# A change to a kernel

A Trainium2 kernel in Tile. Each change is traced through the code before it is run; then its result is given, and at the end why.

## The inputs

From the reference program:

~~~python
D_MODEL = 1024
BATCH = 1
SEQ = 512
DEPTH = 1
M_HEADS = 4
M_V_DIM = 128
M_QK_DIM = 64
M_CHUNK = 64
A_HEADS = 8
A_HEAD_DIM = 64
WINDOWS = (128, 512, 2048)
DILATIONS = (1, 4, 16)
ROT_DIM = A_HEAD_DIM // 4
ROPE_THETA = 500000.0
MIX_WIDTH = M_HEADS * M_V_DIM + A_HEADS * A_HEAD_DIM
IN_SPLITS = (M_HEADS * M_QK_DIM, M_HEADS * M_QK_DIM, M_HEADS * M_V_DIM, M_HEADS * M_V_DIM,
             4 * M_HEADS, A_HEADS * A_HEAD_DIM, A_HEADS * A_HEAD_DIM, A_HEADS * A_HEAD_DIM)
IN_COLS = sum(IN_SPLITS)
D_FF = 2816
N_MOD = 9
HALF_STEP = 0.5
EPS = 1e-6
NEG_INF = -1e30
kernel_name = 'hybrid_mlstm_dilated_attn_macaron_adaln'
_drawn_inputs = setup_inputs
def setup_inputs(seed: int = 0) -> dict:
    key = jax.random.key(seed)
    ks = jax.random.split(key, 20)
    f32 = jnp.float32
    def nrm(k, shape, scale):
        return jax.random.normal(k, shape, f32) * scale
    gate_bias = (nrm(ks[9], (DEPTH, 4, M_HEADS), 0.1)
                 + jnp.array([0.0, 1.0, 0.0, 1.0], f32)[None, :, None]
                 * jnp.linspace(3.0, 6.0, M_HEADS, dtype=f32)[None, None, :])
    return {
        'x': nrm(ks[0], (BATCH, SEQ, D_MODEL), 1.0),
        'c': nrm(ks[1], (BATCH, D_MODEL), 1.0),
        'w_ada': nrm(ks[2], (DEPTH, D_MODEL, N_MOD * D_MODEL), 0.5 * D_MODEL ** -0.5),
        'b_ada': nrm(ks[3], (DEPTH, N_MOD * D_MODEL), 0.02),
        'g_ffn1': 1.0 + nrm(ks[4], (DEPTH, D_MODEL), 0.02),
        'w_gu1': nrm(ks[5], (DEPTH, D_MODEL, 2 * D_FF), D_MODEL ** -0.5),
        'w_down1': nrm(ks[6], (DEPTH, D_FF, D_MODEL), D_FF ** -0.5),
        'g_mix': 1.0 + nrm(ks[7], (DEPTH, D_MODEL), 0.02),
        'w_in': nrm(ks[8], (DEPTH, D_MODEL, IN_COLS), D_MODEL ** -0.5),
        'gate_bias': gate_bias,
        'g_q': 1.0 + nrm(ks[10], (DEPTH, A_HEAD_DIM), 0.02),
        'g_k': 1.0 + nrm(ks[11], (DEPTH, A_HEAD_DIM), 0.02),
        'g_mh': 1.0 + nrm(ks[12], (DEPTH, M_HEADS * M_V_DIM), 0.02),
        'w_out': nrm(ks[13], (DEPTH, MIX_WIDTH, D_MODEL), MIX_WIDTH ** -0.5),
        'g_ffn2': 1.0 + nrm(ks[14], (DEPTH, D_MODEL), 0.02),
        'w_gu2': nrm(ks[15], (DEPTH, D_MODEL, 2 * D_FF), D_MODEL ** -0.5),
        'w_down2': nrm(ks[16], (DEPTH, D_FF, D_MODEL), D_FF ** -0.5),
        'g_final': 1.0 + nrm(ks[17], (DEPTH, D_MODEL), 0.02),
    }
def setup_inputs(seed=0):
    import zlib
    import numpy as np
    out = dict(_drawn_inputs(seed))
    spreads = {}
    factors = {'b_ada': 2.734,
     'g_ffn1': 8.0,
     'g_mix': 8.0,
     'g_q': 8.0,
     'g_k': 8.0,
     'g_mh': 64.0,
     'g_ffn2': 23.037,
     'g_final': 8.246}
    for name, (base, spread) in spreads.items():
        noise = np.random.default_rng([zlib.crc32(name.encode()), seed]).standard_normal(out[name].shape)
        drawn = base * np.exp(spread * noise) if base else spread * noise
        out[name] = __import__('jax').numpy.asarray(drawn.astype(out[name].dtype))
    for name, factor in factors.items():
        out[name] = (out[name] * factor).astype(out[name].dtype)
    return out
~~~

## The kernel

This version passes the check below. Parts that the changes do not touch are left out, as marked.

~~~python
import math
from contextlib import ExitStack
import concourse.bass as bass
from concourse import mybir
from concourse._compat import with_exitstack
from concourse.masks import make_identity
F32 = mybir.dt.float32
F32R = mybir.dt.float32r
BF16 = mybir.dt.bfloat16
AF = mybir.ActivationFunctionType
ALU = mybir.AluOpType
AX = mybir.AxisListType
P = 128
S = 512
D = 1024
KT = D // P
NT = S // P
DFF = 2816
NF = DFF // P
NFIRST = (3, 2)
MH = 4
DK = 64
DV = 128
AH = 8
HD = 64
EPS = 1e-6
BIG = 1e30
GROWS = 100
GR = 36
DOWN_CHUNKS = (((0, 6), (6, 11)), ((11, 17), (17, 22)))
NPOOL = (1, 3)
HALF = NF // 2
LAST_CHUNKS = ((11, 15), (15, 19), (19, 22))
@with_exitstack
def layer(ctx: ExitStack, tc, t: dict, out):
    nc = tc.nc
    PSUM = bass.MemoryType.PSUM
    const = ctx.enter_context(tc.tile_pool(name="const", bufs=1))
    wpool = ctx.enter_context(tc.tile_pool(name="wpool", bufs=1))
    act = ctx.enter_context(tc.tile_pool(name="act", bufs=1))
    banks = ctx.enter_context(ExitStack())
    psum = []
    def share_banks(**tags):
        banks.close()
        pool = banks.enter_context(tc.tile_pool(name="psum", bufs=1, space=PSUM))
        psum[:] = [pool, tags]
    def ps(tag):
        pool, tags = psum
        return pool.tile([P, S], F32, tag=f"ps_{tag}", bufs=tags[tag], name="ps")
    share_banks(a=4, b=2, c=2)
    zeros = const.tile([P, P], BF16, name="zeros")
    nc.vector.memset(zeros, 0.0)
    zeros_s = zeros[:, None, :].to_broadcast([P, NT, P])
    for _ in range(6):
        nc.tensor.matmul(ps("b"), zeros, zeros_s, start=True, stop=True)
    def open_bank(o):
        n = o.shape[1]
        nc.tensor.matmul(o, zeros, zeros_s[:, :n // P] if n >= P else zeros[:, :n], start=True, stop=False)
    early = ExitStack()
    ep = early.enter_context(tc.tile_pool(name="early", bufs=1))
    crow = ep.tile([1, D], F32, name="crow")
    nc.sync.dma_start(crow, t["c"])
    csb = ep.tile([P, D], F32, name="csb")
    xt = []
    for k in range(KT):
        xk = act.tile([P, S], F32, tag="x", bufs=KT, name=f"x{k}")
        nc.sync.dma_start(xk, t["xT"][k])
        xt.append(xk)
    vecs = const.tile([P, t["vecs"].shape[1]], F32, name="vecs")
    nc.scalar.dma_start(vecs, t["vecs"])
    bada = vecs[:, 0:72]
    g_ffn1, g_mix, g_ffn2, g_final = (vecs[:, 72 + 8 * i:80 + 8 * i] for i in range(4))
    g_mh = vecs[:, 104:108]
    gbias = vecs[:, 108:109]
    gqk_raw = vecs[:, 109:111]
    ident = const.tile([P, P], F32, name="ident")
    make_identity(nc, ident)
    ones = const.tile([P, P], F32, name="ones")
    nc.vector.memset(ones, 1.0)
    epsc = const.tile([P, 1], F32, name="epsc")
    nc.vector.memset(epsc, EPS)
    dummy = const.tile([P, 1], F32, name="dummy")
    nc.scalar.activation(dummy, epsc, AF.Silu)
    for i in range(2):
        cb = ps("a")
        nc.tensor.matmul(cb, ones[0:1, :], crow[:, i * S:(i + 1) * S], start=True, stop=True)
        nc.scalar.activation(csb[:, i * S:(i + 1) * S], cb, AF.Silu)
    mods = const.tile([P, 72], F32, name="mods")
    def ada(j):
        w = ep.tile([P, D], F32, tag="ada", bufs=3, name="w_ada")
        nc.sync.dma_start(w, t["w_ada"][j])
        junk = ep.tile([P, D], BF16, tag="junk", bufs=1, name="junk")
        nc.vector.scalar_tensor_tensor(junk, w, 1.0, csb, op0=ALU.mult, op1=ALU.mult,
                                       accum_out=mods[:, j:j + 1])
    def split_load(src, cols, raw_dma=None):
        raw = wpool.tile([P, 1024], F32, tag="raw", bufs=4, name="raw")
        (raw_dma or nc.sync).dma_start(raw[:, :cols], src)
        hi = wpool.tile([P, 1024], F32R, tag="hi", bufs=3, name="hi")
        nc.scalar.activation(hi[:, :cols], raw[:, :cols], AF.Copy)
        lo = wpool.tile([P, 1024], F32R, tag="lo", bufs=3, name="lo")
        nc.vector.tensor_sub(lo[:, :cols], raw[:, :cols], hi[:, :cols].bitcast(F32))
        return hi, lo
    def mm3(o, lh, ll, rh, rl, start, stop):
        nc.tensor.matmul(o, lh, rh, start=start, stop=False)
        nc.tensor.matmul(o, ll, rh, start=False, stop=False)
        nc.tensor.matmul(o, lh, rl, start=False, stop=stop)
    WHOLE = slice(0, S)
    HALVES = (slice(0, S // 2), slice(S // 2, S))
    norms = {}
    def norm_add(key, k, xk, cols=WHOLE):
        n = norms.setdefault(key, {})
        if k == 0:
            n["acc"] = act.tile([P, S], F32, tag="sqacc", bufs=1, name="sqacc")
        sq = n["acc"] if k == 0 else act.tile([P, S], F32, tag="sq", bufs=2, name="sq")
        if k == KT - 1:
            n[cols.start] = sq
        nc.scalar.activation(sq[:, cols], xk[:, cols], AF.Square)
        if 0 < k < KT - 1:
            nc.vector.tensor_add(n["acc"][:, cols], n["acc"][:, cols], sq[:, cols])
    def norm_rstd(key, cols, tag):
        st = norms[key]
        blocks = range(cols.start // P, cols.stop // P)
        nb = len(blocks)
        sums = ps(tag)[:, :nb]
        open_bank(sums)
        for last, src in enumerate((st["acc"], st[cols.start])):
            for i, blk in enumerate(blocks):
                nc.tensor.matmul(sums[:, i:i + 1], src[:, blk * P:(blk + 1) * P], ones[:, 0:1],
                                 start=False, stop=bool(last) and i == nb - 1)
        return rstd_from(sums, cols, tag)
    def rstd_from(sums, cols, tag):
        nb = (cols.stop - cols.start) // P
        small = act.tile([P, 2, NT], F32, tag="rs", bufs=2, name="rs")
        nc.scalar.activation(small[:, 0, :nb], sums, AF.Sqrt, bias=epsc, scale=1.0 / D)
        nc.vector.reciprocal(small[:, 1, :nb], small[:, 0, :nb])
        diag = act.tile([P, NT * P], F32, tag="tn", bufs=2, name="diag")[:, cols]
        for i in range(nb):
            nc.vector.tensor_scalar(diag[:, i * P:(i + 1) * P], ident, small[:, 1, i:i + 1], None, op0=ALU.mult)
        rb = ps(tag)[:, :nb * P]
        nc.tensor.matmul(rb, ones, diag, start=True, stop=True)
        return rb
    def preload(func, after):
        nc.scalar.activation(dummy, after[:, 0:1], func, scale=0.0, bias=epsc)
    def coefs(g, j_sh, j_sc, ks):
        co = coef_tiles[j_sc]
        for k0, k1 in ks:
            nc.vector.scalar_tensor_tensor(co[:, 0, k0:k1], mods[:, j_sc * 8 + k0:j_sc * 8 + k1], 1.0,
                                           bada[:, j_sc * 8 + k0:j_sc * 8 + k1], op0=ALU.add, op1=ALU.add)
            nc.vector.tensor_mul(co[:, 0, k0:k1], co[:, 0, k0:k1], g[:, k0:k1])
            nc.vector.tensor_add(co[:, 1, k0:k1], mods[:, j_sh * 8 + k0:j_sh * 8 + k1],
                                 bada[:, j_sh * 8 + k0:j_sh * 8 + k1])
    coef_tiles = {j: const.tile([P, 2, KT], F32, name=f"coef{j}") for j in (1, 4, 7)}
    gate_tiles = {j: const.tile([P, KT], F32, name=f"gate{j}") for j in (2, 5, 8)}
    def gate_coef(j, half):
        g = gate_tiles[j]
        nc.vector.tensor_add(g, mods[:, j * 8:j * 8 + 8], bada[:, j * 8:j * 8 + 8])
        if half:
            nc.vector.tensor_scalar(g, g, 0.5, None, op0=ALU.mult)
    def modulated(k, j_sc, parts, into=None, offload=False):
        co = coef_tiles[j_sc]
        sc, sh = co[:, 0, k:k + 1], co[:, 1, k:k + 1]
        if into is None:
            into = (act.tile([P, S], F32R, tag="hh", bufs=KT, name="hh"),
                    act.tile([P, S], F32R, tag="hl", bufs=KT, name="hl"))
        hh, hl = into
        for c, rb in parts:
            tn = act.tile([P, S], F32, tag="tn", bufs=2, name="tn")
            nc.vector.tensor_mul(tn[:, c], xt[k][:, c], rb)
            nc.scalar.activation(hh[:, c], tn[:, c], AF.Identity, bias=sh, scale=sc)
            hf = act.tile([P, S], F32, tag="hf", bufs=2, name="hf")
# ... lines 171 to 176 left out
    class Entry:
        def __init__(self, key, j_sc, n_first):
            self.key, self.j_sc, self.n_first = key, j_sc, n_first
            self.hs = [None] * KT
            self.rb = act.tile([P, S], F32, tag="rbs", bufs=1, name="rbs")
        def start(self, cols):
            half = norm_rstd(self.key, cols, "c")
            for k in range(self.n_first):
                self.hs[k] = modulated(k, self.j_sc, [(cols, half)], self.hs[k])
            nc.scalar.activation(self.rb[:, cols], half, AF.Copy)
        def run(self, block):
            for cols in HALVES:
                for k in range(self.n_first):
                    block(k, self.hs[k], cols)
            for k in range(self.n_first, KT):
                self.hs[k] = modulated(k, self.j_sc, [(WHOLE, self.rb)])
                block(k, self.hs[k], WHOLE)
            return self.hs
    def ffn(n, first, fill, j_sc, j_gt, norm_key, before_last, after_half):
# ... lines 196 to 198 left out
        with tc.tile_pool(name=f"ffn{n}", bufs=1) as fp:
            ah, al = [], []
            def swiglu(pg, pu):
                sg = fp.tile([P, S], F32, tag="sg", bufs=2, name="sg")
                nc.scalar.activation(sg, pg, AF.Silu)
                af = fp.tile([P, S], F32, tag="af", bufs=2, name="af")
                nc.vector.tensor_mul(af, sg, pu)
                h = fp.tile([P, S], F32R, tag="ah", bufs=HALF + 1, name="ah")
                nc.scalar.activation(h, af, AF.Copy)
                lo = fp.tile([P, S], F32R, tag="al", bufs=HALF + 1, name="al")
                nc.vector.tensor_sub(lo, af, h.bitcast(F32))
                ah.append(h)
                al.append(lo)
                return sg
# ... lines 213 to 217 left out
            def block(k, h, cols):
                if k % per == 0 and k // per not in wts:
                    wts[k // per] = split_load(wa[k // per], 256 * nf * per)
                hi, lo = wts[k // per]
                for i in range(2 * nf):
                    c = slice((k % per) * 256 * nf + i * P, (k % per) * 256 * nf + (i + 1) * P)
                    mm3(acc[i][:, cols], hi[:, c], lo[:, c], h[0][:, cols], h[1][:, cols],
                        n == 1 and k == 0, k == KT - 1)
# ... lines 226 to 279 left out
    ssum = act.tile([P, 1, NT], F32, tag="ssum", bufs=1, name="ssum")
    sq1 = act.tile([P, S], F32, tag="sqacc", bufs=1, name="sqacc")
    last = act.tile([P, S], F32, tag="hl", bufs=KT, name="sq")
    for k in range(KT):
        sq = sq1 if k == 0 else last if k == KT - 1 else act.tile([P, S], F32, tag="hl", bufs=KT, name="sq")
# ... lines 285 to 296 left out
    def first1(block):
        hs = []
        for k in range(KT):
            ada(8 + k)
            ada(k)
            coefs(g_ffn1, 0, 1, [(k, k + 1)])
            hs.append(modulated(k, 1, [(WHOLE, rb1)], offload=True))
            block(k, hs[k], WHOLE)
        return hs
    slots = 2 * KT + NF - NFIRST[0] - 4
# ... lines 307 to 310 left out
    def do_fill1(i):
        for j in fill1.get(i, []):
            ada(j)
    def before_mixer():
        coefs(g_mix, 3, 4, [(0, KT)])
        gate_coef(5, False)
# ... lines 317 to 319 left out
    with ExitStack() as mctx:
        mx = mctx.enter_context(tc.tile_pool(name="mixer", bufs=1))
        cst = mx.tile([P, NT, 32], F32, name="cst")
        nc.scalar.dma_start(cst, t["rope"])
        nmask = mx.tile([P, 896], F32, name="nmask")
        nc.scalar.dma_start(nmask, t["nmask"])
        grow = mx.tile([P, 32], F32, name="grow")
        nc.scalar.dma_start(grow, t["g_rot"].partition_broadcast(P))
        sel = mx.tile([P, GR], F32R, name="sel")
        nc.vector.tensor_add(sel[:GROWS], ident[:GROWS, 0:GR], ident[:GROWS, 64:GROWS])
        tri = mx.tile([P, 2, P], BF16, name="tri")
        nc.scalar.dma_start(tri, t["tri"])
        gcol = mx.tile([P, 2], F32, name="gcol")
# ... lines 333 to 336 left out
        rtab = mx.tile([P, 2, 2, NT, 16], F32, name="rtab")
# ... lines 338 to 345 left out
        def win(name, chunk):
            return split_load(t[name][chunk], 1024)
        vps = [ps("a") for _ in range(NT)]
        wv = {}
        def v_block(k, h, cols):
            if k // 2 not in wv:
                wv[k // 2] = win("w_mv", k // 2)
            hi, lo = wv[k // 2]
            w = slice(k % 2 * 512, k % 2 * 512 + 512)
            for i in range(cols.start // P, cols.stop // P):
                ts = slice(i * P, (i + 1) * P)
                mm3(vps[i], h[0][:, ts], h[1][:, ts], hi[:, w], lo[:, w], k == 0, k == KT - 1)
        hs = into_mixer.run(v_block)
        mv = mx.tile([P, NT, MH, DV + 1], F32, name="mv")
        nc.gpsimd.memset(mv[:, :, :, DV:DV + 1], 1.0)
        for a in range(NT):
            nc.any.tensor_copy(mv[:, a, :, 0:DV], vps[a].rearrange("p (h d) -> p h d", d=DV))
        def token_major(name, tag):
            out_ps = [ps(tag) for _ in range(NT)]
            for c in range(4):
                hi, lo = win(name, c)
                for i in range(NT):
                    ts = slice(i * P, (i + 1) * P)
                    for kk in range(2):
                        k = 2 * c + kk
                        w = slice(kk * 512, kk * 512 + 512)
                        mm3(out_ps[i], hs[k][0][:, ts], hs[k][1][:, ts], hi[:, w], lo[:, w],
                            k == 0, k == KT - 1)
            return out_ps
        def feature_major(name, m, tag, rows=P):
            hi, lo = split_load(t[name] if m is None else t[name][m], KT * rows)
            o = ps(tag)[:rows]
            for k in range(KT):
                w = slice(k * rows, (k + 1) * rows)
                mm3(o, hi[:, w], lo[:, w], *hs[k], k == 0, k == KT - 1)
            return o
        def newton(y, v, tmp):
            nc.vector.tensor_mul(tmp, y, y)
            nc.vector.tensor_mul(tmp, tmp, v)
            nc.vector.tensor_scalar(tmp, tmp, -0.5, 1.5, op0=ALU.mult, op1=ALU.add)
            nc.vector.tensor_mul(y, y, tmp)
        def qk_norm(src, i):
            ssq = mx.tile([P, 4, NT * AH], F32, tag="ssq", bufs=2, name="ssq")
            xn = mx.tile([P, NT, AH, HD], F32, tag="xn", bufs=1, name="xn")
            for a in range(NT):
                nc.scalar.activation(xn[:, a].rearrange("p h d -> p (h d)"), src[a], AF.Copy)
            for a in range(NT):
                sq = act.tile([P, AH, HD], F32, tag="sq", bufs=2, name="sq")
                nc.scalar.activation(sq, xn[:, a], AF.Square)
                nc.vector.tensor_reduce(ssq[:, 0, a * AH:(a + 1) * AH], sq, axis=AX.X, op=ALU.add)
            nc.vector.tensor_scalar(ssq[:, 1], ssq[:, 0], 1.0 / HD, EPS, op0=ALU.mult, op1=ALU.add)
            nc.scalar.activation(ssq[:, 2], ssq[:, 1], AF.Sqrt)
            nc.vector.reciprocal(ssq[:, 2], ssq[:, 2])
            newton(ssq[:, 2], ssq[:, 1], ssq[:, 3])
            for a in range(NT):
                r = ssq[:, 2, a * AH:(a + 1) * AH][:, :, None].to_broadcast([P, AH, HD])
                nc.gpsimd.tensor_mul(xn[:, a], xn[:, a], r)
                rot = act.tile([P, 2, AH, 16], F32, tag="tn", bufs=2, name="rot")
                cc = rtab[:, i, 0, a][:, None, :].to_broadcast([P, AH, 16])
                nc.gpsimd.tensor_mul(rot[:, 0], xn[:, a, :, 0:16], cc)
                for b in range(2):
                    ss = rtab[:, i, 1, a, 8 * b:8 * b + 8][:, None, :].to_broadcast([P, AH, 8])
                    nc.gpsimd.tensor_mul(rot[:, 1, :, 8 * b:8 * b + 8], xn[:, a, :, 8 - 8 * b:16 - 8 * b], ss)
                nc.gpsimd.tensor_add(xn[:, a, :, 0:16], rot[:, 0], rot[:, 1])
            return xn
        def qk_transposed(xn, i, tag):
            res = []
            for p in range(AH // 2):
                pt = ps(tag)
                for a in range(NT):
                    nc.tensor.transpose(pt[:, a * P:(a + 1) * P], xn[:, a, 2 * p:2 * p + 2, :], ident)
                xT = mx.tile([P, S], F32, tag="qkT", bufs=8, name="qkT")
                nc.scalar.activation(xT, pt, AF.Copy, scale=gcol[:, i:i + 1])
                res.append(xT)
            return res
        gps = feature_major("w_gate", None, "b", GROWS)
        li, lf, ff, aa = (mx.tile([P, S], F32, tag="hsum", bufs=4, name="gt")[:GR] for _ in range(4))
        gg, m_, gtmp, zero = (mx.tile([P, S], F32, tag="probT", bufs=5, name="gt")[:GR] for _ in range(4))
        nc.gpsimd.memset(ff, 0.0)
        nc.gpsimd.memset(gg, 0.0)
        lfb = mx.tile([P, 1], F32, name="lfb")
        nc.vector.tensor_copy(lfb[:GR], gbias[64:GROWS])
# ... lines 428 to 430 left out
        nc.scalar.activation(gtmp, lf, AF.Abs)
        nc.scalar.activation(gtmp, gtmp, AF.Exp, scale=-1.0)
        nc.scalar.activation(gtmp, gtmp, AF.Ln, bias=1.0)
        nc.vector.scalar_tensor_tensor(lf, lf, 0.0, gtmp, op0=ALU.min, op1=ALU.subtract)
        nc.gpsimd.memset(zero, 0.0)
        def along(ap, rows, d):
            return ap[rows] if d == 0 else ap[rows, ::-1]
        for d in range(2):
            r = slice(32 * d, 32 * d + 4)
            nc.vector.tensor_tensor_scan(along(ff, r, d), along(lf, r, d), along(zero, r, d), 0.0,
                                         op0=ALU.add, op1=ALU.add)
        nc.vector.tensor_sub(aa, li, ff)
        for d in range(2):
            r = slice(32 * d, 32 * d + 4)
            nc.vector.tensor_tensor_scan(along(gg, r, d), along(aa, r, d), along(aa, r, d), -3e38,
                                         op0=ALU.max, op1=ALU.max)
        nc.vector.tensor_add(m_, ff, gg)
        gst = mx.tile([P, S], F32R, name="gst")
        nc.gpsimd.memset(gst.bitcast(F32), 0.0)
        nc.vector.tensor_copy(gst[0:GR], gg)
        nc.vector.tensor_sub(gst[64:GROWS], gg, gst[0:GR].bitcast(F32))
        mqT = []
        for i in range(4):
            x = mx.tile([P, S], F32, tag="mqk", bufs=4, name="mqk")
            nc.scalar.activation(x, feature_major("w_mqk", i, "a"), AF.Copy, scale=1.0 if i < 2 else DK ** -0.5)
            mqT.append(x)
        amT = mx.tile([P, 2, NT, GR], F32, name="amT")
        for i, src in enumerate((aa, m_)):
            pt = ps("b")
            for a in range(NT):
                nc.tensor.transpose(pt[:, a * GR:(a + 1) * GR], src[:, a * P:(a + 1) * P], ident[:GR, :GR])
            dst = amT[:, i].rearrange("p a b -> p (a b)")
            if i == 0:
                nc.vector.tensor_copy(dst, pt[:, :NT * GR])
            else:
                nc.scalar.activation(dst, pt[:, :NT * GR], AF.Exp, scale=-1.0)
        def before_ffn2():
            coefs(g_ffn2, 6, 7, [(0, KT)])
        into_ffn2 = Entry("n3", 7, 4)
        def out_proj(half, hm, tag):
            def block(m, i, w, cols, o):
                for kk in range(4):
                    c = slice(i * 512 + kk * P, i * 512 + (kk + 1) * P)
                    mm3(o[:, cols], w[0][:, c], w[1][:, c], hm[kk][0][:, cols], hm[kk][1][:, cols],
                        kk == 0, kk == 3)
                nc.vector.scalar_tensor_tensor(xt[m][:, cols], o[:, cols], gate_tiles[5][:, m:m + 1],
                                               xt[m][:, cols], op0=ALU.mult, op1=ALU.add)
                if half == 1:
                    norm_add("n3", m, xt[m], cols)
            for c in range(2 if half else 4):
                w = split_load(t["w_out"][half, c], 1024)
                for i in range(2):
                    block(2 * c + i, i, w, WHOLE, ps(tag))
            if half == 1:
                before_ffn2()
                ws = [split_load(t["w_out"][half, c], 1024) for c in (2, 3)]
                for cols in HALVES:
                    for c in range(2):
                        for i in range(2):
                            block(4 + 2 * c + i, i, ws[c], cols, ps(tag))
                    into_ffn2.start(cols)
        def part(e, d, b):
            if d == 0:
                return e[b][:, b * P:], b
            return e[b + 1][:, :(b + 1) * P], 0
        def decays(h):
            tags = ["hm"] * (NT + 1) if h % 2 else ["probT"] * (NT + 1)
            e = [mx.tile([P, S], F32, tag=g, bufs=5 if g == "probT" else 8, name="e") for g in tags]
            for d in range(2):
                col = 32 * d + h
                g = ps("b")
                nc.tensor.matmul(g, sel[:GROWS, col:col + 1].to_broadcast([GROWS, P]), gst[:GROWS],
                                 start=True, stop=True)
                bs = list(range(NT)) if d == 0 else list(range(NT - 1, -1, -1))
                for b in bs:
                    w, t0 = part(e, d, b)
                    n = w.shape[1]
                    dg = g[:, b * P:(b + 1) * P]
                    nc.vector.tensor_add(dg, dg, tri[:, d])
                    nc.scalar.activation(w, g[:, t0 * P:t0 * P + n], AF.Exp,
                                         bias=amT[:, 0, b, col:col + 1], scale=-1.0)
            return e
        def weights(h, e, b):
            rows = slice(64 * (h % 2), 64 * (h % 2) + 64)
            qk = ps("c")
            nc.tensor.matmul(qk, mqT[2 + h // 2][rows, b * P:(b + 1) * P], mqT[h // 2][rows, :],
                             start=True, stop=True)
            for d in range(2):
                w, t0 = part(e, d, b)
                n = w.shape[1]
                nc.vector.tensor_mul(w, w, qk[:, t0 * P:t0 * P + n])
        def states(h, e, a, hsum):
            num = ps("c")
            for d in range(2):
                bs = list(range(0, a + 1)) if d == 0 else list(range(a, NT))
                for b in bs:
                    w, t0 = part(e, d, b)
                    o = (a - t0) * P
                    nc.tensor.matmul(num[:, 256 * d:256 * d + DV + 1], w[:, o:o + P], mv[:, b, h],
                                     start=b == bs[0], stop=b == bs[-1])
            dn = mx.tile([P, 2], F32, tag="dn", bufs=2, name="dn")
            nv = num.rearrange("p (d x) -> p d x", d=2)
            nc.vector.scalar_tensor_tensor(dn, nv[:, :, DV], -1.0, amT[:, 1, a, h:h + 33:32],
                                           op0=ALU.mult, op1=ALU.max)
            nc.vector.tensor_max(dn, nv[:, :, DV], dn)
            nc.vector.reciprocal(dn, dn)
            hb = act.tile([P, DV], F32, tag="hf", bufs=2, name="hb")
            nc.scalar.activation(hb, nv[:, 1, :DV], AF.Copy, scale=dn[:, 1:2])
            nc.vector.scalar_tensor_tensor(hsum[:, a], nv[:, 0, :DV], dn[:, 0:1], hb,
                                           op0=ALU.mult, op1=ALU.add)
        def head_ms(hsum):
            sq = act.tile([P, S], F32, tag="sq", bufs=2, name="sq").rearrange("p (a d) -> p a d", a=NT)
            nc.scalar.activation(sq, hsum, AF.Square)
            hss = mx.tile([P, 4, NT], F32, tag="hss", bufs=MH, name="hss")
            nc.vector.tensor_reduce(hss[:, 0], sq, axis=AX.X, op=ALU.add)
            nc.vector.tensor_scalar(hss[:, 1], hss[:, 0], 1.0 / DV, EPS, op0=ALU.mult, op1=ALU.add)
            return hss
        def head_out(h, hsum, hss):
            nc.scalar.activation(hss[:, 2], hss[:, 1], AF.Sqrt)
            nc.vector.reciprocal(hss[:, 2], hss[:, 2])
            newton(hss[:, 2], hss[:, 1], hss[:, 3])
            pt = ps("w")
            for a in range(NT):
                nc.vector.tensor_scalar(hsum[:, a], hsum[:, a], hss[:, 2, a:a + 1], None, op0=ALU.mult)
                nc.tensor.transpose(pt[:, a * P:(a + 1) * P], hsum[:, a], ident)
            hf = act.tile([P, S], F32, tag="hf", bufs=2, name="hf")
            nc.vector.scalar_tensor_tensor(hf, pt, g_mh[:, h:h + 1], sig[:, h], op0=ALU.mult, op1=ALU.mult)
            hh, hl = (mx.tile([P, S], F32R, tag="hm", bufs=8, name="hm") for _ in range(2))
            nc.scalar.activation(hh, hf, AF.Copy)
            nc.vector.tensor_sub(hl, hf, hh.bitcast(F32))
            return hh, hl
        def head(h):
            e = decays(h)
            for b in range(NT):
                weights(h, e, b)
            hsum = mx.tile([P, S], F32, tag="hsum", bufs=4, name="hsum").rearrange("p (a d) -> p a d", a=NT)
            for a in range(NT):
                states(h, e, a, hsum)
            return hsum, head_ms(hsum)
        heads = [head(0)]
        xq = qk_norm(token_major("w_aq", "a"), 0)
        heads.append(head(1))
        kps = token_major("w_ak", "a")
        qT = qk_transposed(xq, 0, "b")
        xk = qk_norm(kps, 1)
        heads.append(head(2))
        sig = mx.tile([P, MH, S], F32, name="sig")
        for h in range(MH):
            nc.any.tensor_copy(sig[:, h], feature_major("w_mo", h, "a"))
        kT = qk_transposed(xk, 1, "b")
        heads.append(head(3))
        vps = token_major("w_av", "a")
        vah = mx.tile([P, NT, AH * HD], F32R, name="vah")
        val = mx.tile([P, NT, AH * HD], F32R, tag="xn", bufs=1, name="val")
        for a in range(NT):
            nc.scalar.activation(vah[:, a], vps[a], AF.Copy)
            nc.vector.tensor_sub(val[:, a], vps[a], vah[:, a].bitcast(F32))
        def stacked(j):
            p = j // 2
            own, other = slice(64 * (j % 2), 64 * (j % 2) + 64), slice(64 - 64 * (j % 2), 128 - 64 * (j % 2))
            qs = mx.tile([P, S], F32R, tag="mqk", bufs=4, name="qs")
            kd = mx.tile([P, S], F32R, tag="mqk", bufs=4, name="kd")
            kl = mx.tile([P, S], F32R, tag="hsum", bufs=4, name="kl")
            nc.scalar.activation(qs[own], qT[p][own], AF.Copy)
            nc.scalar.activation(kd[own], kT[p][own], AF.Copy)
            nc.gpsimd.tensor_sub(qs[other], qT[p][own], qs[own].bitcast(F32))
            nc.vector.tensor_copy(kd[other], kd[own])
            nc.gpsimd.tensor_sub(kl[own], kT[p][own], kd[own].bitcast(F32))
            return qs, kd, kl, own
        def scores(j, parts):
            qs, kd, kl, own = parts
            rd = mx.tile([P, 3, NT], F32, tag="rd", bufs=4, name="rd")
            prob = []
            for a in range(NT):
                ts = slice(a * P, (a + 1) * P)
                sc = ps("sc")
                nc.tensor.matmul(sc, qs[:, ts], kd, start=True, stop=False)
                nc.tensor.matmul(sc, qs[own, ts], kl[own], start=False, stop=True)
                pr = act.tile([P, S], F32, tag="hh", bufs=KT, name="prob")
                o = 384 - a * P
                nc.vector.tensor_tensor_reduce(pr, sc, nmask[:, o:o + S], 1.0, 3e38, ALU.add, ALU.min,
                                               rd[:, 0, a:a + 1])
                nc.scalar.activation(pr, pr, AF.Exp, bias=rd[:, 0, a:a + 1], scale=-1.0,
                                     accum_out=rd[:, 1, a:a + 1])
                prob.append(pr)
            nc.vector.reciprocal(rd[:, 2], rd[:, 1])
            for a in range(NT):
                if a in NPOOL:
                    nc.gpsimd.tensor_mul(prob[a], prob[a], rd[:, 2, a:a + 1].to_broadcast([P, S]))
                else:
                    nc.vector.tensor_scalar(prob[a], prob[a], rd[:, 2, a:a + 1], None, op0=ALU.mult)
            return prob
        def transposed(prob):
            pts = []
            for b in range(NT):
                pt = ps("pt")
                for a in range(NT):
                    nc.tensor.transpose(pt[:, a * P:(a + 1) * P], prob[a][:, b * P:(b + 1) * P], ident)
                ph = act.tile([P, S], F32R, tag="hl", bufs=KT, name="ph")
                nc.scalar.activation(ph, pt, AF.Copy)
                pl = mx.tile([P, S], F32R, tag="probT", bufs=5, name="pl")
                nc.vector.tensor_sub(pl, pt, ph.bitcast(F32))
                pts.append((ph, pl))
            return pts
        def values(j, pts, out):
            own, pair = slice(64 * (j % 2), 64 * (j % 2) + 64), slice(j // 2 * P, j // 2 * P + P)
            o = ps("o")
            for b in range(NT):
                mm3(o, vah[:, b, pair], val[:, b, pair], *pts[b], b == 0, b == NT - 1)
            hh, hl = out
            nc.scalar.activation(hh[own], o[own], AF.Copy)
            nc.vector.tensor_sub(hl[own], o[own], hh[own].bitcast(F32))
        share_banks(sc=2, pt=2, o=2, w=2)
        ha = []
        parts = [stacked(0), stacked(1)]
        nxt = scores(0, parts[0])
        for j in range(AH):
            prob = nxt
            if j + 2 < AH:
                parts.append(stacked(j + 2))
            if j + 1 < AH:
                nxt = scores(j + 1, parts[j + 1])
            pts = transposed(prob)
            if j == 0:
                nc.scalar.activation(sig.rearrange("p h s -> p (h s)"), sig.rearrange("p h s -> p (h s)"),
                                     AF.Sigmoid)
                hm = [head_out(i, *x) for i, x in enumerate(heads)]
            if j % 2 == 0:
                ha.append([mx.tile([P, S], F32R, tag="qkT", bufs=8, name="ha") for _ in range(2)])
            values(j, pts, ha[-1])
        out_proj(0, hm, "w")
        share_banks(a=4, b=2, c=2)
        out_proj(1, ha, "a")
    def finish(cols):
        rb4 = norm_rstd("n4", cols, "c")
        for m in range(KT):
            y = act.tile([P, S], F32, tag="hh", bufs=KT, name="y")[:, cols]
            nc.vector.scalar_tensor_tensor(y, xt[m][:, cols], g_final[:, m:m + 1], rb4,
                                           op0=ALU.mult, op1=ALU.mult)
            nc.sync.dma_start(out[m][:, cols], y)
    ffn(2, into_ffn2.run, lambda i: None, 7, 8, "n4", lambda: None, finish)
def _layout(x, c, w_ada, b_ada, g_ffn1, w_gu1, w_down1, g_mix, w_in, gate_bias, g_q, g_k, g_mh,
            w_out, g_ffn2, w_gu2, w_down2, g_final):
    import numpy as np
    a = {}
    f = lambda v: np.ascontiguousarray(v)
    a["xT"] = f(np.asarray(x)[0].T.reshape(KT, P, S))
    a["c"] = f(np.asarray(c))
    a["w_ada"] = f(np.asarray(w_ada)[0].T.reshape(72, P, D))
    def cols(v):
        return np.asarray(v)[0].reshape(-1, P).T
    gb = np.zeros((P, 1), np.float32)
    gate_bias = np.asarray(gate_bias)[0]
    for row, kind in ((0, 0), (32, 2), (64, 1), (96, 3)):
        gb[row:row + MH, 0] = gate_bias[kind]
    gq, gk = np.asarray(g_q)[0], np.asarray(g_k)[0]
    two = np.stack([np.concatenate([gq, gq]), np.concatenate([gk, gk])], axis=1)
    a["vecs"] = f(np.concatenate([cols(b_ada), cols(g_ffn1), cols(g_mix), cols(g_ffn2), cols(g_final),
                                  cols(g_mh), gb, two], axis=1))
    a["g_rot"] = f(np.concatenate([gq[:16], gk[:16]])[None, :])
    for n, gu, dn in ((1, w_gu1, w_down1), (2, w_gu2, w_down2)):
        w = np.asarray(gu)[0].reshape(KT, P, 2, NF, P).transpose(3, 0, 1, 2, 4)
        nf = NFIRST[n - 1]
        per = 1024 // (256 * nf)
        a[f"w_guA{n}"] = f(w[:nf].transpose(1, 2, 0, 3, 4).reshape(KT // per, per, P, nf * 256)
                           .transpose(0, 2, 1, 3).reshape(KT // per, P, per * nf * 256))
        a[f"w_guB{n}"] = f(w[nf:].reshape(NF - nf, 2, 4, P, 256).transpose(0, 1, 3, 2, 4)
                           .reshape(NF - nf, 2, P, 1024))
        a[f"w_down{n}"] = f(np.asarray(dn)[0].reshape(NF, P, KT, P).transpose(2, 1, 0, 3)
                            .reshape(KT, P, NF * P))
    w = np.asarray(w_in)[0]
    offs = dict(w_mv=512, w_aq=1552, w_ak=2064, w_av=2576)
    for name, o in offs.items():
        a[name] = f(w[:, o:o + 512].reshape(4, 2, P, 512).transpose(0, 2, 1, 3).reshape(4, P, 1024))
    for name, o in dict(w_mqk=0, w_mo=1024).items():
        a[name] = f(w[:, o:o + 512].reshape(KT, P, 4, P).transpose(2, 1, 0, 3).reshape(4, P, 1024))
    g = w[:, 1536:1552].reshape(KT, P, 4, MH)
    wg = np.zeros((P, KT, GROWS), w.dtype)
    for row, kind in ((0, 0), (32, 2), (64, 1), (96, 3)):
        wg[:, :, row:row + MH] = g[:, :, kind].transpose(1, 0, 2)
    a["w_gate"] = f(wg.reshape(P, KT * GROWS))
    a["w_out"] = f(np.asarray(w_out)[0].reshape(2, 4, P, 4, 2, P).transpose(0, 3, 2, 4, 1, 5)
                   .reshape(2, 4, P, 1024))
    a.update(_constants())
    return a
def _constants():
    import ml_dtypes
    import numpy as np
    a = {}
    half = HD // 8
    inv = np.float32(500000.0) ** (np.float32(-2.0) * np.arange(half, dtype=np.float32) / np.float32(16))
    ang = (np.arange(S, dtype=np.float32)[:, None] * inv.astype(np.float32)[None, :]).astype(np.float32)
# ... lines 723 to 732 left out
    a["tri"] = tri.astype(ml_dtypes.bfloat16)
    return a
def kernel(**inputs):
    import concourse.bacc as _bacc
    import concourse.tile as _tile
    import numpy as _np
    from concourse.bass_utils import run_bass_kernel_spmd as _run
    nc = _bacc.Bacc("TRN2", target_bir_lowering=False, num_devices=1)
    arrays, aps = {}, {}
    for name, a in _layout(**{k: _np.asarray(v) for k, v in inputs.items()}).items():
        arrays[f"in_{name}_dram"] = a
        aps[name] = nc.dram_tensor(f"in_{name}_dram", a.shape, mybir.dt.from_np(a.dtype),
                                   kind="ExternalInput").ap()
    out = nc.dram_tensor("out_0_dram", (KT, P, S), F32, kind="ExternalOutput").ap()
# ... lines 747 to 749 left out
    got = r.results[0]["out_0_dram"]
    return _np.ascontiguousarray(got.reshape(D, S).T)[None]
~~~

## The check

Each version is built for the chip and then run in the instruction-level simulator with its race detector on. The run must end, and the outputs must be finite and agree with the reference within bounds. A version can fail by a data race, a semaphore race, a deadlock, NaN or inf, wrong values, a read of memory that it has not written, or a refusal by the build. The simulator fills memory that was never written with NaN and refuses most reads of bytes that still belong to an earlier tile. Tile gives a tile its slot at its first write; tiles of one tag take their slots in the order in which the code first writes them, while other ready work may be reordered; a deadlock over slots is found when the kernel is built.

## Change 1, to the kernel above

~~~diff
--- before.py
+++ after.py
@@ -38,16 +38,9 @@
     const = ctx.enter_context(tc.tile_pool(name="const", bufs=1))
     wpool = ctx.enter_context(tc.tile_pool(name="wpool", bufs=1))
     act = ctx.enter_context(tc.tile_pool(name="act", bufs=1))
-    banks = ctx.enter_context(ExitStack())
-    psum = []
-    def share_banks(**tags):
-        banks.close()
-        pool = banks.enter_context(tc.tile_pool(name="psum", bufs=1, space=PSUM))
-        psum[:] = [pool, tags]
+    psum = ctx.enter_context(tc.tile_pool(name="psum", bufs=1, space=PSUM))
     def ps(tag):
-        pool, tags = psum
-        return pool.tile([P, S], F32, tag=f"ps_{tag}", bufs=tags[tag], name="ps")
-    share_banks(a=4, b=2, c=2)
+        return psum.tile([P, S], F32, tag=f"ps_{tag}", bufs=4 if tag == "a" else 2, name="ps")
     zeros = const.tile([P, P], BF16, name="zeros")
     nc.vector.memset(zeros, 0.0)
     zeros_s = zeros[:, None, :].to_broadcast([P, NT, P])
@@ -449,11 +442,26 @@
         nc.gpsimd.memset(gst.bitcast(F32), 0.0)
         nc.vector.tensor_copy(gst[0:GR], gg)
         nc.vector.tensor_sub(gst[64:GROWS], gg, gst[0:GR].bitcast(F32))
-        mqT = []
+        own = (slice(0, 64), slice(64, P))
+        mqs, mkd, mkl = [], [], []
         for i in range(4):
-            x = mx.tile([P, S], F32, tag="mqk", bufs=4, name="mqk")
-            nc.scalar.activation(x, feature_major("w_mqk", i, "a"), AF.Copy, scale=1.0 if i < 2 else DK ** -0.5)
-            mqT.append(x)
+            o = feature_major("w_mqk", i, "a")
+            if i >= 2:
+                mkl.append(mx.tile([P, S], F32R, tag="hm", bufs=8, name="mkl"))
+            for j in range(2):
+                r, other = own[j], own[1 - j]
+                if i < 2:
+                    x = mx.tile([P, S], F32R, tag="vah", bufs=4, name="mqs")
+                    nc.scalar.activation(x[r], o[r], AF.Copy, scale=DK ** -0.5)
+                    nc.vector.scalar_tensor_tensor(x[other], o[r], DK ** -0.5, x[r].bitcast(F32),
+                                                   op0=ALU.mult, op1=ALU.subtract)
+                    mqs.append(x)
+                else:
+                    x = mx.tile([P, S], F32R, tag="mqk", bufs=4, name="mkd")
+                    nc.scalar.activation(x[r], o[r], AF.Copy)
+                    nc.vector.tensor_copy(x[other], x[r])
+                    nc.vector.tensor_sub(mkl[-1][r], o[r], x[r].bitcast(F32))
+                    mkd.append(x)
         amT = mx.tile([P, 2, NT, GR], F32, name="amT")
         for i, src in enumerate((aa, m_)):
             pt = ps("b")
@@ -511,10 +519,10 @@
                                          bias=amT[:, 0, b, col:col + 1], scale=-1.0)
             return e
         def weights(h, e, b):
-            rows = slice(64 * (h % 2), 64 * (h % 2) + 64)
             qk = ps("c")
-            nc.tensor.matmul(qk, mqT[2 + h // 2][rows, b * P:(b + 1) * P], mqT[h // 2][rows, :],
-                             start=True, stop=True)
+            r, ss = own[h % 2], slice(b * P, (b + 1) * P)
+            nc.tensor.matmul(qk, mkd[h][:, ss], mqs[h], start=True, stop=False)
+            nc.tensor.matmul(qk, mkl[h // 2][r, ss], mqs[h][r], start=False, stop=True)
             for d in range(2):
                 w, t0 = part(e, d, b)
                 n = w.shape[1]
@@ -549,7 +557,7 @@
             nc.scalar.activation(hss[:, 2], hss[:, 1], AF.Sqrt)
             nc.vector.reciprocal(hss[:, 2], hss[:, 2])
             newton(hss[:, 2], hss[:, 1], hss[:, 3])
-            pt = ps("w")
+            pt = ps("c")
             for a in range(NT):
                 nc.vector.tensor_scalar(hsum[:, a], hsum[:, a], hss[:, 2, a:a + 1], None, op0=ALU.mult)
                 nc.tensor.transpose(pt[:, a * P:(a + 1) * P], hsum[:, a], ident)
@@ -567,46 +575,30 @@
             for a in range(NT):
                 states(h, e, a, hsum)
             return hsum, head_ms(hsum)
-        heads = [head(0)]
-        xq = qk_norm(token_major("w_aq", "a"), 0)
-        heads.append(head(1))
-        kps = token_major("w_ak", "a")
-        qT = qk_transposed(xq, 0, "b")
-        xk = qk_norm(kps, 1)
-        heads.append(head(2))
-        sig = mx.tile([P, MH, S], F32, name="sig")
-        for h in range(MH):
-            nc.any.tensor_copy(sig[:, h], feature_major("w_mo", h, "a"))
-        kT = qk_transposed(xk, 1, "b")
-        heads.append(head(3))
-        vps = token_major("w_av", "a")
-        vah = mx.tile([P, NT, AH * HD], F32R, name="vah")
-        val = mx.tile([P, NT, AH * HD], F32R, tag="xn", bufs=1, name="val")
-        for a in range(NT):
-            nc.scalar.activation(vah[:, a], vps[a], AF.Copy)
-            nc.vector.tensor_sub(val[:, a], vps[a], vah[:, a].bitcast(F32))
         def stacked(j):
             p = j // 2
-            own, other = slice(64 * (j % 2), 64 * (j % 2) + 64), slice(64 - 64 * (j % 2), 128 - 64 * (j % 2))
+            r, other = own[j % 2], own[1 - j % 2]
             qs = mx.tile([P, S], F32R, tag="mqk", bufs=4, name="qs")
             kd = mx.tile([P, S], F32R, tag="mqk", bufs=4, name="kd")
             kl = mx.tile([P, S], F32R, tag="hsum", bufs=4, name="kl")
-            nc.scalar.activation(qs[own], qT[p][own], AF.Copy)
-            nc.scalar.activation(kd[own], kT[p][own], AF.Copy)
-            nc.gpsimd.tensor_sub(qs[other], qT[p][own], qs[own].bitcast(F32))
-            nc.vector.tensor_copy(kd[other], kd[own])
-            nc.gpsimd.tensor_sub(kl[own], kT[p][own], kd[own].bitcast(F32))
-            return qs, kd, kl, own
+            nc.scalar.activation(qs[r], qT[p][r], AF.Copy)
+            nc.scalar.activation(kd[r], kT[p][r], AF.Copy)
+            nc.gpsimd.tensor_sub(qs[other], qT[p][r], qs[r].bitcast(F32))
+            nc.vector.tensor_copy(kd[other], kd[r])
+            nc.gpsimd.tensor_sub(kl[r], kT[p][r], kd[r].bitcast(F32))
+            return qs, kd, kl
         def scores(j, parts):
-            qs, kd, kl, own = parts
+            qs, kd, kl = parts
+            r = own[j % 2]
             rd = mx.tile([P, 3, NT], F32, tag="rd", bufs=4, name="rd")
             prob = []
             for a in range(NT):
                 ts = slice(a * P, (a + 1) * P)
-                sc = ps("sc")
+                sc = ps("b")
                 nc.tensor.matmul(sc, qs[:, ts], kd, start=True, stop=False)
-                nc.tensor.matmul(sc, qs[own, ts], kl[own], start=False, stop=True)
-                pr = act.tile([P, S], F32, tag="hh", bufs=KT, name="prob")
+                nc.tensor.matmul(sc, qs[r, ts], kl[r], start=False, stop=True)
+                pr = (act.tile([P, S], F32, tag="hh", bufs=KT, name="prob") if j else
+                      mx.tile([P, S], F32, tag="probT", bufs=5, name="prob"))
                 o = 384 - a * P
                 nc.vector.tensor_tensor_reduce(pr, sc, nmask[:, o:o + S], 1.0, 3e38, ALU.add, ALU.min,
                                                rd[:, 0, a:a + 1])
@@ -620,37 +612,55 @@
                 else:
                     nc.vector.tensor_scalar(prob[a], prob[a], rd[:, 2, a:a + 1], None, op0=ALU.mult)
             return prob
-        def transposed(prob):
+        def transposed(j, prob):
             pts = []
             for b in range(NT):
-                pt = ps("pt")
+                pt = ps("c")
                 for a in range(NT):
                     nc.tensor.transpose(pt[:, a * P:(a + 1) * P], prob[a][:, b * P:(b + 1) * P], ident)
                 ph = act.tile([P, S], F32R, tag="hl", bufs=KT, name="ph")
                 nc.scalar.activation(ph, pt, AF.Copy)
-                pl = mx.tile([P, S], F32R, tag="probT", bufs=5, name="pl")
+                pl = (mx.tile([P, S], F32R, tag="probT", bufs=5, name="pl") if j else
+                      act.tile([P, S], F32R, tag="hh", bufs=KT, name="pl"))
                 nc.vector.tensor_sub(pl, pt, ph.bitcast(F32))
                 pts.append((ph, pl))
             return pts
         def values(j, pts, out):
-            own, pair = slice(64 * (j % 2), 64 * (j % 2) + 64), slice(j // 2 * P, j // 2 * P + P)
-            o = ps("o")
+            r, pair = own[j % 2], slice(j // 2 * P, j // 2 * P + P)
+            o = ps("a")
             for b in range(NT):
-                mm3(o, vah[:, b, pair], val[:, b, pair], *pts[b], b == 0, b == NT - 1)
+                mm3(o, vah[b][:, pair], val[:, b, pair], *pts[b], b == 0, b == NT - 1)
             hh, hl = out
-            nc.scalar.activation(hh[own], o[own], AF.Copy)
-            nc.vector.tensor_sub(hl[own], o[own], hh[own].bitcast(F32))
-        share_banks(sc=2, pt=2, o=2, w=2)
-        ha = []
+            nc.scalar.activation(hh[r], o[r], AF.Copy)
+            nc.vector.tensor_sub(hl[r], o[r], hh[r].bitcast(F32))
+        heads = [head(0)]
+        xq = qk_norm(token_major("w_aq", "a"), 0)
+        heads.append(head(1))
+        kps = token_major("w_ak", "a")
+        qT = qk_transposed(xq, 0, "b")
+        xk = qk_norm(kps, 1)
+        heads.append(head(2))
+        sig = mx.tile([P, MH, S], F32, name="sig")
+        for h in range(MH):
+            nc.any.tensor_copy(sig[:, h], feature_major("w_mo", h, "a"))
+        kT = qk_transposed(xk, 1, "b")
+        heads.append(head(3))
         parts = [stacked(0), stacked(1)]
         nxt = scores(0, parts[0])
+        vps = token_major("w_av", "a")
+        vah = [mx.tile([P, AH * HD], F32R, tag="vah", bufs=4, name="vah") for _ in range(NT)]
+        val = mx.tile([P, NT, AH * HD], F32R, tag="xn", bufs=1, name="val")
+        for a in range(NT):
+            nc.scalar.activation(vah[a], vps[a], AF.Copy)
+            nc.vector.tensor_sub(val[:, a], vps[a], vah[a].bitcast(F32))
+        ha = []
         for j in range(AH):
             prob = nxt
             if j + 2 < AH:
                 parts.append(stacked(j + 2))
             if j + 1 < AH:
                 nxt = scores(j + 1, parts[j + 1])
-            pts = transposed(prob)
+            pts = transposed(j, prob)
             if j == 0:
                 nc.scalar.activation(sig.rearrange("p h s -> p (h s)"), sig.rearrange("p h s -> p (h s)"),
                                      AF.Sigmoid)
@@ -658,16 +668,22 @@
             if j % 2 == 0:
                 ha.append([mx.tile([P, S], F32R, tag="qkT", bufs=8, name="ha") for _ in range(2)])
             values(j, pts, ha[-1])
-        out_proj(0, hm, "w")
-        share_banks(a=4, b=2, c=2)
+        out_proj(0, hm, "a")
         out_proj(1, ha, "a")
     def finish(cols):
         rb4 = norm_rstd("n4", cols, "c")
+        rb = act.tile([P, S], F32, tag="rbs", bufs=1, name="rbs")[:, cols]
+        nc.scalar.activation(rb, rb4, AF.Copy)
         for m in range(KT):
             y = act.tile([P, S], F32, tag="hh", bufs=KT, name="y")[:, cols]
-            nc.vector.scalar_tensor_tensor(y, xt[m][:, cols], g_final[:, m:m + 1], rb4,
-                                           op0=ALU.mult, op1=ALU.mult)
-            nc.sync.dma_start(out[m][:, cols], y)
+            if m % 3 == 2:
+                xg = act.tile([P, S], F32, tag="hl", bufs=KT, name="xg")[:, cols]
+                nc.scalar.activation(xg, xt[m][:, cols], AF.Copy, scale=g_final[:, m:m + 1])
+                nc.gpsimd.tensor_mul(y, xg, rb)
+            else:
+                nc.vector.scalar_tensor_tensor(y, xt[m][:, cols], g_final[:, m:m + 1], rb4,
+                                               op0=ALU.mult, op1=ALU.mult)
+            (nc.sync if m % 2 else nc.scalar).dma_start(out[m][:, cols], y)
     ffn(2, into_ffn2.run, lambda i: None, 7, 8, "n4", lambda: None, finish)
 def _layout(x, c, w_ada, b_ada, g_ffn1, w_gu1, w_down1, g_mix, w_in, gate_bias, g_q, g_k, g_mh,
             w_out, g_ffn2, w_gu2, w_down2, g_final):
~~~

### Trace

**Step 1. The hunks in order.**
- H1: one PSUM pool for the whole kernel, tags `ps_a` 4, others 2; `share_banks` is removed.
- H2: `mqT` is replaced by `mqs` (4 tiles, tag "vah", bufs 4), `mkd` (4 tiles, "mqk", bufs 4) and `mkl` (2 tiles, "hm", bufs 8), all F32R; the scale moves from k to q.
- H3: `weights` becomes two accumulating matmuls into `ps("c")`.
- H4: `head_out` uses `ps("c")`.
- H5: the main sequence moves below the helpers; `own` is now the outer pair.
- H6: `scores` uses `ps("b")`; `prob` of j=0 goes to "probT".
- H7: `transposed` uses `ps("c")`; `pl` of j=0 goes to "hh"; `values` uses `ps("a")` and `vah[b]`.
- H8: `stacked(0)`, `stacked(1)` and `scores(0)` come before `token_major("w_av")`; `vah` is four tiles of tag "vah".
- H9: `out_proj(0, hm, "a")`.
- H10: `finish` adds `rb` ("rbs"), `xg` ("hl"), a GpSimd multiply and DMAs from two queues.

**Step 2. PSUM and SBUF space.** The printed tags are now a, b, c: 4+2+2 = 8 banks of [128, 512] fp32. In SBUF the old `vah` held 4·512·4 = 8192 bytes per partition, and tag "vah" holds 4 × 2048 = 8192. Every other new tile joins an existing tag at 2048 bytes. There is no growth.

**Step 3. Values of H2 and H3.** `mqs[h]` comes from i = h//2, j = h%2, rows `own[h%2]`, which matches the old `rows`. It holds q_hi in r and q_lo in `other`. `mkd[h]` holds k_hi in both halves. The first matmul gives k_hi·q_hi + k_hi·q_lo over 128 rows. The second gives k_lo·q_hi from `mkl[h // 2][r]`, and both halves of each `mkl` are written, by j=0 and j=1. The factor 0.125 sits once, on q. The result is the old product up to the lo·lo term.

**Step 4. Operands of H2.** `scalar_tensor_tensor(x[other], o[r], ..., x[r])` has one PSUM input and one SBUF input, both starting on the same partition. The Trainium skill, "VectorE: DVE Perf Modes", has the back end refuse SBUF inputs with different start partitions; here only one input is in SBUF. `tensor_sub(mkl[-1][r], o[r], x[r])` has the same shape. Both matmuls of a pair write one PSUM tile in program order, with the second operand pair starting on the same partition r. No illegal operand turns up.

**Step 5. Does tag "hm" (8 slots) hold `mkl` beside the decay tiles?** `mkl[0]` and `mkl[1]` take 2. `decays(1)` takes 5, making 7. `mkl[0]` is free after `weights(1, ...)`, and the five `e` after `states(1, ...)`. `decays(3)` takes 5 beside `mkl[1]`, making 6. The 8 `hm` tiles of `head_out` come after head 3 has finished reading. The count never passes 8.

**Step 6. Tags "vah" and "mqk".** `vah[0..3]` need the slots of `mqs[0..3]`, whose last readers are `weights(0..3)`, all earlier in the code. `stacked(0)` and `stacked(1)` need four "mqk" slots, held by `mkd[0..3]` and freed by the same matmuls. Both tags close.

**Step 7. Tag "hsum" (4 slots): who frees a slot for `kl`?** After `head(3)` the four `hsum` tiles fill the tag. Each is last read in `head_out`: `nc.tensor.transpose(pt[...], hsum[:, a], ident)`. `stacked(0)` writes `kl` with `nc.gpsimd.tensor_sub(kl[r], ...)`, so `kl0` waits on a `head_out`. `scores(0)` reads `kl[r]`, so it also waits. This held before the change too, and it resolved because `head_out` is written later but could run earlier: `ps("w")` was a tag whose first tiles belonged to `head_out`, so nothing stood in front of them.

**Step 8. The same wait after H4 and H7.** Both helpers now use `ps_c`. The write order in trip j=0 is `pts = transposed(j, prob)` first, with four `ps("c")` tiles, then `hm = [head_out(i, *x) ...]`, with four more. Tiles of one tag are first written in code order, so the `pt` of `head_out(0)` cannot be written before the four `pt` of `transposed(0)`. The chain runs:
- `pt` of `head_out(0)` waits for `pt` b=0..3 of `transposed(0)`, by tag order;
- those transposes read `prob[a]` from `scores(0)`;
- `prob[a]` is written from `sc`, whose second matmul reads `kl[r]` of `stacked(0)`;
- `kl0` needs an "hsum" slot, and all four hold `heads[0..3]`;
- any `hsum` is released only after the transposes into the `pt` of its `head_out`.

The chain returns to its start.

**Step 9. Is there a way out?** Tag "hsum" also carried `li, lf, ff, aa`. These four gave their slots to the four `hsum` tiles, so no fifth slot exists; the `bufs=4` is unchanged in the diff. `head_ms` reads `hsum` but is not its last reader. `head_out(1..3)` stand behind `head_out(0)` in `ps_c`, so no other head can free a slot first. `kl` is written before `pt` of `transposed(0)` on every schedule, since the data flows that way. No printed line breaks the cycle, and it rests on slots and tag order only.

**Step 10. `prob` and `pl` of j=0.** `prob0` takes four of the five "probT" slots, free since head 2. "hh" and "hl" hold `hs` (8 each) until `token_major("w_av")` has read them; that call depends on nothing from `scores(0)`. Then `prob1` takes 4 "hh" slots and `pl0` takes 4, making 8. `prob2` waits for `values(0)` to free `pl0`, and `values(0)` does not need `prob2`. `pl1` takes "probT" after `transposed(0)` has read `prob0`. These would resolve if step 8 did.

**Step 11. `ps_a` and H9.** The order is four `vps`, eight `o` of `values`, then the tiles of `out_proj`. Each is evacuated by lines that directly follow it. `out_proj(0)` now follows `values(7)` by tag order, which costs overlap only. `val` takes "xn" after `qk_transposed(xk, ...)` has read `xk`.

**Step 12. H10.** `rb` is written on `cols` by the activation and read on the same `cols`. Its single slot is freed once `into_ffn2.run` has read `self.rb`. For m = 2 and 5, GpSimd reads `xg` and `rb`, both SBUF, which suits the rule in the Trainium skill, "PSUM — Partial Sum Buffer", that GpSimd has no PSUM access. The other six m read `rb4` on VectorE as before. The value is x·g·rstd on both paths. The state of "hl" when `finish` is called depends on lines of `ffn` that are left out. The store DMAs write disjoint `out[m][:, cols]`.

**Step 13. Forecast.** Space, operands and values show no fault in the printed lines. The one fault found is the cycle of step 8: `kl` waits for an "hsum" slot, the slot waits for `head_out`, and `head_out` waits in `ps_c` behind `transposed(0)`, which needs `kl`. It holds on every schedule, and a deadlock over slots is found at the build, before any simulated access. The version is expected to fail as a deadlock.

Verdict before the run: it deadlocks (chance of passing: 4 in 100).

### Result

The version deadlocked.

~~~text
DeadlockException: Deadlock detected!
Tile ps_4446 (needed by I-4447, InstMatmult from kernel.py::598) is waiting for a slot of tag 'ps_b' of pool 'psum' (bufs=2); all of that tag's slots are held by ps_4434, ps_4440.
Tile qs_4600 (needed by I-4603, InstActivation from kernel.py::584) is waiting for a slot of tag 'mqk' of pool 'mixer' (bufs=4); all of that tag's slots are held by kd_4418, kd_4426, qs_4417, qs_4425.
Tile kl_4419 (needed by I-4424, InstTensorTensor from kernel.py::588) is waiting for a slot of tag 'hsum' of pool 'mixer' (bufs=4); all of that tag's slots are held by hsum_3519, hsum_3795, hsum_4099, hsum_4359.
Tile hi_5463 (needed by I-5464, InstActivation from kernel.py::92) is waiting for a slot of tag 'hi' (without tag= or offset=, a tile's tag is its name) of pool 'wpool' (bufs=3); all of that tag's slots are held by hi_5361, hi_5395, hi_5429.
Tile raw_5583 (needed by I-5584, InstDMACopy from kernel.py::90) is waiting for a slot of tag 'raw' (without tag= or offset=, a tile's tag is its name) of pool 'wpool' (bufs=4); all of that tag's slots are held by raw_5461, raw_5495, raw_5534, raw_5577.
If the tiles on a line above must be live at the same time, raise bufs= for their tag or give some of them another tag.
  line 763, in kernel: with _tile.TileContext(nc) as tc:
~~~

## Trying a fix

Step 8 found this cycle. `kl_4419` is its `kl0`, and the four `hsum_*` holders await `head_out`. `ps_4434` and `ps_4440` are unfinished score banks behind it. Writing `head_out` before `transposed(0)` removes the backward `ps_c` edge while keeping the shared bank pool.

~~~diff
--- before.py
+++ after.py
@@ -661,9 +661,9 @@
             if j + 1 < AH:
                 nxt = scores(j + 1, parts[j + 1])
-            pts = transposed(j, prob)
             if j == 0:
                 nc.scalar.activation(sig.rearrange("p h s -> p (h s)"), sig.rearrange("p h s -> p (h s)"),
                                      AF.Sigmoid)
                 hm = [head_out(i, *x) for i, x in enumerate(heads)]
+            pts = transposed(j, prob)
             if j % 2 == 0:
                 ha.append([mx.tile([P, S], F32R, tag="qkT", bufs=8, name="ha") for _ in range(2)])
~~~

The four `head_out` banks now follow only head 3 in `ps_c`, and their inputs need neither `kl` nor `prob`. They free all four "hsum" slots for `kl0` to `kl3`. Their eight "hm" tiles need only finished heads, and `pl0` still follows `prob1` in "hh", four plus four. The remaining risk is a second fault in the left-out `ffn` lines or in `finish`, which the build stop hid. Chance of passing: 86 in 100.

The patched version passed the check.

The run confirms that writing `head_out` before `transposed(0)` ends the deadlock; it tests the new order alone, and the patched version was not run on a chip. The patch cures the fault and keeps every part of the change. It gives up letting the banks of `transposed(0)` go first. "follow only head 3" is false: heads 0 to 2 write `ps_c` earlier too. Calling `head_out` directly after `head(3)` is another place, if the `AF.Sigmoid` activation of `sig` moves in front of it; this was not run.

## Why change 1 failed

The rule that decides the case is stated with the check: tiles of one tag are first written in code order, while other ready work may be reordered. The order within a tag therefore acts as a dependency.

The wait of `kl` on "hsum" also stands in the original kernel. There `ps("w")` kept the tiles of `head_out` out of the tag of `transposed`, so `head_out` could run ahead and free the slots.

On a chip. The build stops while the instructions are being ordered, so no program exists and nothing reaches a chip.

The trace in hindsight. Steps 7 and 8 decided it, and both hold. The close of step 10, that its tiles would resolve if step 8 did, is too broad. It holds for the patched version, where all four `head_out` calls are written first. It would not hold for a repair that freed only the `kl` of `stacked(0)` from "hsum".

Such a repair would leave a second loop (not run). The `pl` tiles of j=0 follow the `prob` tiles of `scores(1)` in "hh", and those need the `kl` of `stacked(1)`. With 2 `ps_c` slots, the third `pt` of `transposed(0)` waits for the first `pl`, and `head_out` would still stand behind it. The patched order removes this loop as well.

Step 12 rested on left-out lines of `ffn`. The patched version keeps the printed lines of `finish` and passed, which settles the "hl" doubt.

To carry over. When a change merges tags in a Tile kernel, check each helper that used to run ahead of its place in the code to free slots. List the tiles now written before it in the merged tag, and test whether any of them needs, directly or through other tiles, a slot that only this helper releases.
